# A change to a kernel

A Trainium2 kernel in raw Bass for eight cores. Each change is traced through the code before it is run; then its result is given, and at the end why.

## The reference

~~~python
import jax, jax.numpy as jnp
from jax import lax
import numpy as np
D_MODEL = 1024
BATCH = 8
SEQ = 4096
DEPTH = 1
MLSTM_HEADS = 4
MLSTM_DIM = D_MODEL
MLSTM_HEAD_DIM = MLSTM_DIM // MLSTM_HEADS
MLSTM_CHUNK = 64
CONV_WIDTH = 3
SGU_DIM = D_MODEL
SGU_GROUPS = 8
SGU_GROUP_DIM = SGU_DIM // SGU_GROUPS
SGU_CHUNK = 128
FF_DIM = 4 * D_MODEL
N_BRANCH = 2
N_GATE_ROWS = 4
F_BIAS_LO = 3.0
F_BIAS_HI = 6.0
EPS = 1e-6
IN_SIZES = (2 * MLSTM_DIM, MLSTM_DIM, MLSTM_DIM, SGU_DIM, SGU_DIM, N_BRANCH * D_MODEL, N_GATE_ROWS * MLSTM_HEADS)
D_IN = 2 * MLSTM_DIM + MLSTM_DIM + MLSTM_DIM + SGU_DIM + SGU_DIM + N_BRANCH * D_MODEL + N_GATE_ROWS * MLSTM_HEADS
kernel_name = 'hybrid_mlstm_sgu_block'
def rmsnorm(x, g):
    xf = x.astype(jnp.float32)
    y = xf * lax.rsqrt(jnp.mean(xf * xf, axis=-1, keepdims=True) + EPS)
    return (y * g.astype(jnp.float32)).astype(x.dtype)
def layernorm(x, g, b):
    xf = x.astype(jnp.float32)
    mu = jnp.mean(xf, axis=-1, keepdims=True)
    var = jnp.mean(jnp.square(xf - mu), axis=-1, keepdims=True)
    y = (xf - mu) * lax.rsqrt(var + EPS) * g.astype(jnp.float32) + b.astype(jnp.float32)
    return y.astype(x.dtype)
def modulate(h, shift, scale):
    return h * (1 + scale[:, None, :]) + shift[:, None, :]
def centred_conv(x, w, b):
    pad = CONV_WIDTH // 2
    S = x.shape[1]
    xp = jnp.pad(x, ((0, 0), (pad, pad), (0, 0)))
    y = b
    for j in range(CONV_WIDTH):
        y = y + xp[:, j:j + S, :] * w[j]
    return y
def mlstm_scan(q, k, v, li, lf):
    B, H, S, dk = q.shape
    dv = v.shape[-1]
    L = MLSTM_CHUNK
    NC = S // L
    def chunks(a):
        return jnp.moveaxis(a.reshape((B, H, NC, L) + a.shape[3:]), 2, 0)
    mask = jnp.tril(jnp.ones((L, L), dtype=bool))
    def step(carry, xs):
        C, n, m = carry
        qc, kc, vc, lic, lfc = xs
        b = jnp.cumsum(lfc, axis=-1)
        bL = b[..., -1]
        Dm = b[..., :, None] - b[..., None, :] + lic[..., None, :]
        Dm = jnp.where(mask, Dm, -jnp.inf)
        inter = b + m[..., None]
        m_t = jnp.maximum(inter, jnp.max(Dm, axis=-1))
        w_inter = jnp.exp(inter - m_t)
        P = jnp.exp(Dm - m_t[..., None]) * jnp.einsum('bhtd,bhsd->bhts', qc, kc)
        num = w_inter[..., None] * jnp.einsum('bhtd,bhde->bhte', qc, C) + jnp.einsum('bhts,bhse->bhte', P, vc)
        den = w_inter * jnp.einsum('bhtd,bhd->bht', qc, n) + jnp.sum(P, axis=-1)
        h = num / jnp.maximum(jnp.abs(den), jnp.exp(-m_t))[..., None]
        g = bL[..., None] - b + lic
        m_new = jnp.maximum(bL + m, jnp.max(g, axis=-1))
        wk = jnp.exp(g - m_new[..., None])[..., None] * kc
        decay = jnp.exp(bL + m - m_new)
        C_new = decay[..., None, None] * C + jnp.einsum('bhsd,bhse->bhde', wk, vc)
        n_new = decay[..., None] * n + jnp.sum(wk, axis=-2)
        return (C_new, n_new, m_new), h
    init = (jnp.zeros((B, H, dk, dv), jnp.float32),
            jnp.zeros((B, H, dk), jnp.float32),
            jnp.zeros((B, H), jnp.float32))
    _, hs = lax.scan(step, init, (chunks(q), chunks(k), chunks(v), chunks(li), chunks(lf)))
    return jnp.moveaxis(hs, 0, 2).reshape(B, H, S, dv)
def mlstm_bidirectional(q, k, v, gates):
    fwd = mlstm_scan(q, k, v, gates[0], jax.nn.log_sigmoid(gates[1]))
    flip = lambda a: jnp.flip(a, axis=2)
    bwd = mlstm_scan(flip(q), flip(k), flip(v), flip(gates[2]), flip(jax.nn.log_sigmoid(gates[3])))
    return fwd + flip(bwd)
def spatial_gating(u, v, ln_g, ln_b, w_s, b_s):
    B, S, _ = v.shape
    NC = S // SGU_CHUNK
    vn = layernorm(v, ln_g, ln_b).reshape(B, NC, SGU_CHUNK, SGU_GROUPS, SGU_GROUP_DIM)
    s = jnp.einsum('gpq,bnqgc->bnpgc', w_s, vn) + b_s.T[None, None, :, :, None]
    return u * s.reshape(B, S, SGU_DIM)
def hybrid_layer(x, mod, norm1_g, norm2_g, w_in, b_if, conv_w, conv_b, mh_g,
                 ln_v_g, ln_v_b, w_s, b_s, w_out, w1, w2):
    B, S, _ = x.shape
    H, dh = MLSTM_HEADS, MLSTM_HEAD_DIM
    sh1, sc1, g1, sh2, sc2, g2 = jnp.split(mod, 6, axis=-1)
    h = modulate(rmsnorm(x, norm1_g), sh1, sc1)
    z = h @ w_in
    cuts = []
    acc = 0
    for sz in IN_SIZES[:-1]:
        acc += sz
        cuts.append(acc)
    qk, v_a, o_a, u_b, v_b, mg_pre, if_pre = jnp.split(z, cuts, axis=-1)
    qk = jax.nn.silu(centred_conv(qk, conv_w, conv_b))
    q_a, k_a = jnp.split(qk, 2, axis=-1)
    def heads(a):
        return a.reshape(B, S, H, dh).transpose(0, 2, 1, 3).astype(jnp.float32)
    qh = heads(q_a) * (dh ** -0.5)
    kh = heads(k_a)
    vh = heads(v_a)
    gates = (if_pre.reshape(B, S, N_GATE_ROWS, H) + b_if).transpose(2, 0, 3, 1).astype(jnp.float32)
    hA = mlstm_bidirectional(qh, kh, vh, gates)
    hA = hA * lax.rsqrt(jnp.mean(hA * hA, axis=-1, keepdims=True) + EPS)
    hA = hA.transpose(0, 2, 1, 3).reshape(B, S, MLSTM_DIM) * mh_g.astype(jnp.float32)
    y_a = hA.astype(x.dtype) * jax.nn.sigmoid(o_a)
    y_b = spatial_gating(jax.nn.gelu(u_b, approximate=False), jax.nn.gelu(v_b, approximate=False),
                         ln_v_g, ln_v_b, w_s, b_s)
    gate_a, gate_b = jnp.split(jax.nn.sigmoid(mg_pre), 2, axis=-1)
    mix = gate_a * y_a + gate_b * y_b
    x = x + g1[:, None, :] * (mix @ w_out)
    h2 = modulate(rmsnorm(x, norm2_g), sh2, sc2)
    x = x + g2[:, None, :] * (jnp.square(jax.nn.relu(h2 @ w1)) @ w2)
    return x
def setup_inputs(seed: int = 0) -> dict:
    key = jax.random.key(seed)
    ks = jax.random.split(key, 20)
    D = D_MODEL
    H = MLSTM_HEADS
    nrm = jax.random.normal
    f32 = jnp.float32
    x = nrm(ks[0], (BATCH, SEQ, D), f32)
    c = nrm(ks[1], (BATCH, D), f32)
    w_ada = nrm(ks[2], (DEPTH, D, 6 * D), f32) * (0.5 * D ** -0.5)
    b_ada = 0.01 * nrm(ks[3], (DEPTH, 6 * D), f32)
    norm1_g = 1.0 + 0.01 * nrm(ks[4], (DEPTH, D), f32)
    norm2_g = 1.0 + 0.01 * nrm(ks[5], (DEPTH, D), f32)
    w_in = nrm(ks[6], (DEPTH, D, D_IN), f32) * D ** -0.5
    f_lin = jnp.linspace(F_BIAS_LO, F_BIAS_HI, H, dtype=f32)
    zeros_h = jnp.zeros((H,), f32)
    b_if = jnp.stack([zeros_h, f_lin, zeros_h, f_lin])[None] + 0.1 * nrm(ks[7], (DEPTH, N_GATE_ROWS, H), f32)
    conv_w = nrm(ks[8], (DEPTH, CONV_WIDTH, 2 * MLSTM_DIM), f32) * CONV_WIDTH ** -0.5
    conv_b = 0.01 * nrm(ks[9], (DEPTH, 2 * MLSTM_DIM), f32)
    mh_g = 1.0 + 0.01 * nrm(ks[10], (DEPTH, MLSTM_DIM), f32)
    ln_v_g = 1.0 + 0.01 * nrm(ks[11], (DEPTH, SGU_DIM), f32)
    ln_v_b = 0.01 * nrm(ks[12], (DEPTH, SGU_DIM), f32)
    w_s = nrm(ks[13], (DEPTH, SGU_GROUPS, SGU_CHUNK, SGU_CHUNK), f32) * SGU_CHUNK ** -0.5
    b_s = 1.0 + 0.1 * nrm(ks[14], (DEPTH, SGU_GROUPS, SGU_CHUNK), f32)
    w_out = nrm(ks[15], (DEPTH, D, D), f32) * D ** -0.5
    w1 = nrm(ks[16], (DEPTH, D, FF_DIM), f32) * D ** -0.5
    w2 = nrm(ks[17], (DEPTH, FF_DIM, D), f32) * FF_DIM ** -0.5
    normf_g = 1.0 + 0.01 * nrm(ks[18], (D,), f32)
    return {'x': x, 'c': c, 'w_ada': w_ada, 'b_ada': b_ada, 'norm1_g': norm1_g, 'norm2_g': norm2_g,
            'w_in': w_in, 'b_if': b_if, 'conv_w': conv_w, 'conv_b': conv_b, 'mh_g': mh_g,
            'ln_v_g': ln_v_g, 'ln_v_b': ln_v_b, 'w_s': w_s, 'b_s': b_s, 'w_out': w_out,
            'w1': w1, 'w2': w2, 'normf_g': normf_g}
def reference(x, c, w_ada, b_ada, norm1_g, norm2_g, w_in, b_if, conv_w, conv_b, mh_g,
              ln_v_g, ln_v_b, w_s, b_s, w_out, w1, w2, normf_g):
    c_act = jax.nn.silu(c)
    for l in range(DEPTH):
        mod = c_act @ w_ada[l] + b_ada[l]
        x = hybrid_layer(x, mod, norm1_g[l], norm2_g[l], w_in[l], b_if[l], conv_w[l], conv_b[l],
                         mh_g[l], ln_v_g[l], ln_v_b[l], w_s[l], b_s[l], w_out[l], w1[l], w2[l])
    return rmsnorm(x, normf_g)
~~~

## The kernel

This version passes the check below. Parts that the changes do not touch are left out, as marked.

~~~python
import numpy as np
import ml_dtypes
from contextlib import ExitStack
import concourse.bass as bass
import concourse.mybir as mybir
from concourse.bass_utils import run_bass_kernel_spmd
F32 = mybir.dt.float32
BF16 = mybir.dt.bfloat16
ALU = mybir.AluOpType
AF = mybir.ActivationFunctionType
D = 1024
S = 4096
# ... lines 13 to 29 left out
class Op:
    __slots__ = ("eng", "fn", "deps", "gid", "seg", "signal", "dsem", "dval", "count", "occ", "lat",
                 "pos", "fin", "nrem", "succ", "rdy", "waits", "is_bar", "line", "soft", "_excl", "rank")
SYNC_LAT = 0.35
class Sched:
    def __init__(self):
        self.all = []
        self.res = {}
# ... lines 38 to 41 left out
    def R(self, *key):
        r = self.res.get(key)
        if r is None:
            r = Res(key)
            self.res[key] = r
        return r
    def op(self, eng, fn, reads=(), writes=(), dsem=None, occ=0.3, lat=None, pace=()):
        o = Op()
        o.eng = eng
        o.fn = fn
# ... lines 52 to 69 left out
        def add(d, is_soft=False):
# ... lines 71 to 94 left out
        if dsem is not None:
            add(dsem.last, is_soft=True)
# ... lines 97 to 110 left out
    def alias(self, old, new):
        prev = []
        for key in old:
            r = self.R(*key)
            prev += ([r.lw] if r.lw is not None else []) + r.rd
        prev = list({o.gid: o for o in prev}.values())
        for key in new:
            r = self.R(*key)
            assert r.lw is None, key
            r.rd = list({o.gid: o for o in r.rd + prev}.values())
    def barrier(self):
        self.seg += 1
    def schedule(self):
# ... lines 124 to 129 left out
        for si, ops in enumerate(segs):
# ... lines 131 to 147 left out
            while left:
                best = None
                for e in ENGS:
# ... lines 151 to 156 left out
                    if best is None or st < best[0]:
                        best = (st, e)
# ... lines 159 to 165 left out
                if o.dsem is not None:
# ... lines 167 to 170 left out
                for sc in o.succ:
                    lat = 0.0 if (sc.eng == o.eng and o.dsem is None) else SYNC_LAT
# ... lines 173 to 177 left out
            for o in ops:
                if o.dsem is not None:
# ... lines 180 to 198 left out
        for e in ENGS:
            seen = {}
            for o in order[e]:
                need = {}
                for d in o.deps:
                    if d.gid in getattr(o, "soft", ()):
                        continue
                    if d.dsem is not None:
                        key, val = d.dsem, d.dval
                    else:
                        if d.eng == e and (e == "pe" or e == "sp" or d.gid in getattr(o, "soft", ())):
                            continue
                        key, val = d.eng, d.pos
# ... lines 212 to 216 left out
                for key, (val, d) in need.items():
                    seen[key] = val
                    if d.dsem is None:
                        d.signal = True
                    o.waits.append(d)
        for e in ENGS:
            c = 0
            for o in order[e]:
                if o.signal and o.dsem is None:
# ... lines 226 to 228 left out
def build_program(debug=False):
    nc = bass.Bass("TRN2", target_bir_lowering=False)
    SCH = Sched()
    R = SCH.R
    def din(name, shape, dt=F32):
        return nc.dram_tensor(name, list(shape), dt, kind="ExternalInput").ap()
# ... lines 235 to 265 left out
    wg_d = [nc.dram_tensor(f"wg{j}_d", [128, 8, 512], BF16, kind=sk).ap() for j in range(4)]
    mixa_d = nc.dram_tensor("mixa_d", [S, D], BF16, kind=sk).ap()
    w1_d = nc.dram_tensor("w1_d", [8, 128, 8, 512], BF16, kind=sk).ap()
    w2_d = nc.dram_tensor("w2_d", [8, 128, 4, 1024], BF16, kind=sk).ap()
    wo_d = nc.dram_tensor("wo_d", [2, 128, 8, 512], BF16, kind=sk).ap()
    es = ExitStack()
    with es:
        arena = es.enter_context(nc.sbuf_tensor("arena", [128, ARENA_WORDS], F32))
        ps_all = es.enter_context(nc.psum_tensor("ps", [128, 4096], F32))[:, :]
        banks = [ps_all[:, i * 512:(i + 1) * 512] for i in range(8)]
        esem = {e: es.enter_context(nc.semaphore(f"sem_{e}")) for e in ENGS}
        nsem = [0]
        def new_dsem():
            nsem[0] += 1
            return DSem(es.enter_context(nc.semaphore(f"dsem{nsem[0]}")))
        ptr = [0]
        regions = []
        def alloc(shape, dt=F32, res=(), at=None):
            n = 1
            for s_ in shape[1:]:
                n *= s_
            nb = (n * (4 if dt == F32 else 2) + 31) // 32 * 32
            if at is None:
                off = ptr[0]
                ptr[0] += nb
            else:
                off = at
            assert off + nb <= ARENA_WORDS * 4, ("arena overflow", off + nb)
            keys = [k if isinstance(k, tuple) else (k,) for k in res]
            old = []
            for r in regions:
                if r[0] < off + nb and off < r[1]:
                    assert r[2] and keys, ("no owner", shape, r)
                    old += r[2]
            regions.append((off, off + nb, keys))
            if old:
                SCH.alias(old, keys)
            ap = arena[:, off // 4:(off + nb) // 4]
            if dt != F32:
                ap = ap.bitcast(dt)
            ap = ap[:, 0:n]
            if len(shape) == 3:
                ap = ap.rearrange("p (a b) -> p a b", a=shape[1], b=shape[2])
            return ap
        def bank_bf(i):
            return banks[i][:, :].bitcast(BF16)
        def PB(i):
            return R("bank", i)
# ... lines 314 to 318 left out
        def E(eng, fn, reads=(), writes=(), occ=0.3):
            return SCH.op(eng, fn, reads, writes, occ=occ)
        def DMA(q, o_ap, i_ap, reads, writes, sem, pace=(), **kw):
            if q == "pool" and sem is None:
                sem = new_dsem()
            nbytes = nfree(o_ap) * o_ap.shape[0] * (4 if o_ap.dtype == F32 else 2)
            return SCH.op(q, lambda e, o_ap=o_ap, i_ap=i_ap, kw=kw: e.dma_start(out=o_ap, in_=i_ap, **kw),
                          reads, writes, dsem=sem, pace=pace, occ=0.4 if q == "sp" else 0.9, lat=3.0 + nbytes / (280e3 if q == 'sp' else 100e3))
        def MMG(items, reads, writes, share=1):
            def fn(e, items=items):
                ins = None
                for (o_, l_, r_, st, sp) in items:
                    ins = e.matmul(o_, l_, r_, start=st, stop=sp)
                return ins
            t = 0.0
            for (o_, l_, r_, st, sp) in items:
                t += max(64, nfree(r_)) * 0.000417 * (4 if l_.dtype == F32 else 1) + 0.0025
            t /= share
            return SCH.op("pe", fn, reads, writes, occ=t, lat=t + 0.15)
        def TRG(items, reads, writes):
            def fn(e, items=items):
                ins = None
                for (o_, i_) in items:
                    ins = e.transpose(o_, i_, ident)
                return ins
# ... lines 344 to 354 left out
        def TS(eng, o_, i_, s1, s2, op0, op1, reads, writes):
            t = vcost(eng, o_) if eng == "dve" else 0.2 + nfree(o_) * 0.0012
            if op1 is None:
                return E(eng, lambda e, o_=o_, i_=i_: e.tensor_scalar(o_, i_, s1, None, op0), reads, writes, t)
            return E(eng, lambda e, o_=o_, i_=i_: e.tensor_scalar(o_, i_, s1, s2, op0, op1), reads, writes, t)
        def TT(eng, o_, a_, b_, op, reads, writes):
            return E(eng, lambda e, o_=o_, a_=a_, b_=b_, op=op: e.tensor_tensor(o_, a_, b_, op), reads, writes,
                     0.6 if op == ALU.pow else vcost(eng, o_))
        def STT(o_, a_, sc, b_, op0, op1, reads, writes):
            return E("dve", lambda e, o_=o_, a_=a_, sc=sc, b_=b_, op0=op0, op1=op1:
                     e.scalar_tensor_tensor(o_, a_, sc, b_, op0, op1), reads, writes, vcost("dve", o_))
# ... lines 366 to 387 left out
        SCH.consts = [R("const", n) for n in range(len(consts))]
        def load_const(n):
            DMA("sp", consts[n][0], consts[n][1], [], [R("const", n)], new_dsem())
# ... lines 391 to 397 left out
        def hTt(kc, i):
            return hT4[:, i // 4, kc, (i % 4) * 128:(i % 4 + 1) * 128]
        base_persist = ptr[0]
        def RH(i):
            return R("hT", i)
# ... lines 403 to 427 left out
        xsem = [new_dsem() for _ in range(NXB)]
        xh = [alloc([128, D], BF16, [("xh", k)]) for k in range(2)]
        junk = alloc([128, D], BF16, ["junk"])
        base_b = ptr[0]
        wst = alloc([128, 8, 512], F32, ["wst"])
        wasem = [new_dsem() for _ in range(8)]
        wad = [hT[:, j * 4096:(j + 1) * 4096].bitcast(F32) for j in (3, 4, 5, 6, 7, 2)] + [wst.rearrange("p a b -> p (a b)")[:, j * 2048:(j + 1) * 2048] for j in range(2)]
        b2sem = [new_dsem() for _ in range(4)]
        rowsem = [new_dsem() for _ in range(4)]
# ... lines 437 to 444 left out
        xsem.extend([new_dsem() for _ in range(2)])
        def load_x(i):
            b_, r_ = xbf(i)
            DMA("sp", b_, x[i * 128:(i + 1) * 128, :], [], r_, xsem[i if i < 5 else (i - 5) % 3])
# ... lines 449 to 453 left out
        for kc in range(8):
# ... lines 455 to 457 left out
            DMA("sp", wad[wi], w_ada[kc * 128:(kc + 1) * 128, 0:2048], [], [R("wad", wi)], wasem[wi])
            if kc == 0:
                for j, src in enumerate((n1gb, lngb, lnbb)):
                    DMA("sp", gu[0][32 * j:32 * j + 1, :], src[0:1, :], [], [R("gu", 0, j % 2)] if j < 2 else [R("gr2")], rowsem[j])
                for j in range(4):
                    DMA("sp", bada[32 * j:32 * j + 1, :], b_ada[0:1, j * 512:(j + 1) * 512], [], [R("bada", j)], b2sem[j])
# ... lines 464 to 470 left out
        for j, dst, key in ((0, A1b, "A1b"), (1, lgs, "lgs"), (2, lbs, "lbs")):
# ... lines 472 to 477 left out
        for kc in range(1, 8):
            ada_mm(kc)
        def load_w(n):
            wi = (n + 1) % 5
            DMA("sp", wad[wi], w_vum[n // 4][:, (n % 4) * 2048:(n % 4 + 1) * 2048], [], [R("wad", wi)], wasem[wi])
# ... lines 483 to 513 left out
        def norm1_b(i):
            b_, r_ = xbf(i)
            k2 = i % 2
# ... lines 517 to 521 left out
        def norm1_t(i):
            k2 = i % 2
# ... lines 524 to 527 left out
        mxb_sem = [new_dsem() for _ in range(5)]
        head_casts = []
        for kind, h in (("q", 0), ("g", 0), ("q", 1), ("q", 2), ("g", 1), ("q", 3), ("g", 2), ("g", 3)):
            for j in range(3 if kind == "q" else 2):
                gs_ = new_dsem()
                for m in range(4):
                    head_casts.append((kind, h, j, m, gs_))
        def cast_next(after):
            if not head_casts:
                return False
            kind, h, j, m, gs_ = head_casts.pop(0)
# ... lines 539 to 546 left out
        wst_sem = new_dsem()
        def mod_load(n):
            c0 = 2048 + n * 512
            DMA("sp", wst, w_ada[:, c0:c0 + 512].rearrange("(kc p) n -> p kc n", p=128), [R("ss", 7 + 3 * n)], [R("wst")], wst_sem)
            for j in range(4):
                DMA("sp", bada[32 * j:32 * j + 1, 0:128], b_ada[0:1, c0 + j * 128:c0 + (j + 1) * 128], [], [R("bada", j)], b2sem[j])
# ... lines 553 to 622 left out
        def y_out(i):
# ... lines 624 to 627 left out
            DMA("sp", mix_d[i * 128:(i + 1) * 128, :], vn[k], [R("vn", k)], [RM(i)], mxb_sem[k])
# ... lines 629 to 758 left out
        wvi = gt["w"]
# ... lines 760 to 776 left out
        tg = [alloc([128, 512], F32, [("tg", k)]) for k in range(2)]
        mxo = [alloc([128, 256], BF16, [("mxo", k)]) for k in range(2)]
        assert ptr[0] <= base_b, (ptr[0], base_b)
        ptr[0] = ARENA_WORDS * 4 - 2048
        hs = [alloc([128, 256], F32, [("hs", k)]) for k in range(2)]
        ptr[0] = base_persist
        wqkv_sem = [new_dsem() for _ in range(3)]
# ... lines 784 to 786 left out
            Cbf[d_] = [alloc([128, 2, 258], BF16, [("Cbf", d_, p)]) for p in range(2)]
        hfo = [alloc([128, 256], F32, [("hfo", k)]) for k in range(2)]
        hfo_sem = [new_dsem() for _ in range(2)]
        hfi = [alloc([128, 256], F32, [("hfi", k)]) for k in range(3)]
        hfi_sem = [new_dsem() for _ in range(3)]
        y2 = [alloc([128, 256], F32, [("y2", k)]) for k in range(2)]
        mxo_sem = [new_dsem() for _ in range(2)]
        mhs = [alloc([128, 256], F32, [("mhs", k)]) for k in range(2)]
# ... lines 795 to 802 stand in the diff
        E("pool", lambda e: e.memset(halo, 0.0), [], [R("halo", c_) for c_ in range(4)])
        def RHF(hh_, i):
            return R("hf_d", hh_ % 2, i)
# ... lines 806 to 814 stand in the diff
        BV, BOG, BN, BD = 2, 3, {"F": 4, "B": 5}, 6
        qctr = [0]
        vctr = [0]
        def next_bv(h, b):
            vctr[0] += 1
            return BV if h > 1 or (h == 1 and b > 0) or vctr[0] % 2 else BOG
        def conv_w(h, ct):
            return (0 if ct < 2 else 8) + h * 2 + (ct % 2)
        def halo_part(h, p_):
            bv = next_bv(h, 0)
            for c_ in range(2):
                MMG([(banks[bv][:, c_ * 14:(c_ + 1) * 14].rearrange("p (b n) -> p b n", b=7), wqkv[p_][:, kc, c_ * 128:(c_ + 1) * 128],
                      hT[:, 511 + kc * 512:511 + kc * 512 + 28672].rearrange("p (b n) -> p b n", n=4096)[:, :, 0:3586:3585], kc == 0, kc == 7)
                     for kc in range(8)], [RH(i) for i in range(NT)] + [R("wqkv", p_)], [PB(bv)])
            zz = banks[bv][:, 0:28].rearrange("p (c b n) -> p c b n", c=2, b=7)
            for c_ in range(2):
                ct = 2 * p_ + c_
                cti = conv_w(h, ct)
                TS("dve", halo[:, ct, 1:8, 0], zz[:, c_, :, 0], cws[:, cti * 3:cti * 3 + 1], None, ALU.mult, None,
                   [PB(bv), RC], [R("halo", ct)])
                TS("dve", halo[:, ct, 0:7, 1], zz[:, c_, :, 1], cws[:, cti * 3 + 2:cti * 3 + 3], None, ALU.mult, None,
                   [PB(bv), RC], [R("halo", ct)])
        def prep_qk(h, b, ct):
            sl = slot_of[(h, b)]
            bk = BQ[qctr[0] % 2]
# ... lines 840 to 890 left out
        def prep_part(h, b, m):
# ... lines 892 to 898 left out
            elif m == 1:
                if b == 0:
                    halo_part(h, 1)
                prep_qk(h, b, 2)
                prep_v(h, b, 0)
            elif m == 2:
                prep_qk(h, b, 3)
                prep_v(h, b, 1)
# ... lines 907 to 919 stand in the diff
            rq = [R("q", sl, 0), R("q", sl, 1)]
            p = parity[dirn] % 2
            cb = Cbf[dirn][p]
            items = []
            if not first:
                items += [(banks[nb][:, 0:257], q[:, j, :], cb[:, j, 0:257], j == 0, False) for j in range(2)]
            items += [(banks[nb][:, 0:257], pS[dirn][k_][:, c_, :], v, first, True)]
            MMG(items, rq + [R("Cbf", dirn, p), R("P", dirn, k_), rv], [PB(nb)])
            if last:
                return
            MMG([(banks[BD + j][:, 0:257], ktS[sl][:, c_, j * 128:(j + 1) * 128], v, True, True) for j in range(2)],
                [R("kt", sl), rv], [PB(BD), PB(BD + 1)])
            dC = ps_all[:, BD * 512:(BD + 2) * 512].rearrange("p (a b) -> p a b", a=2)[:, :, 0:257]
            RCh = R("Chat", dirn)
            if first:
                E("dve", lambda e, o_=Chat[dirn], i_=dC: e.tensor_copy(o_, i_), [PB(BD), PB(BD + 1)], [RCh], 0.7)
            else:
                pi = i - 1 if dirn == "F" else i + 1
                sp_ = gsc["s" + dirn][:, pi * 4 + h:pi * 4 + h + 1]
                STT(Chat[dirn], Chat[dirn], sp_, dC, ALU.mult, ALU.add, [RCh, R("gsc", "s", gpart(pi)), PB(BD), PB(BD + 1)], [RCh])
            parity[dirn] += 1
            p = parity[dirn] % 2
            sc = gsc["s" + dirn][:, i * 4 + h:i * 4 + h + 1]
            if dirn == "F" or h == 3:
                ACTF(Cbf[dirn][p][:, :, 0:257], Chat[dirn], AF.Copy, [RCh, R("gsc", "s", gpart(i))], [R("Cbf", dirn, p)], scale=sc)
            else:
                TS("pool", Cbf[dirn][p][:, :, 0:257], Chat[dirn], sc, 1.0, ALU.mult, ALU.mult, [RCh, R("gsc", "s", gpart(i))], [R("Cbf", dirn, p)])
        pctr = [0]
        def chunk_pair(hF, iF, hB, iB):
            t = pctr[0]
            pctr[0] += 1
            k2 = t % 2
            so = (t % NSM) * 8
            RSM = R("sml", t % NSM)
            if hF is not None:
                recur("F", hF, iF)
            if hB is not None:
                bsl = slice(iB * 128, (iB + 1) * 128)
                k3 = t % 3
# ... lines 959 to 978 stand in the diff
                rb = [PB(BN["F"])]
                dn, rd = sml[:, so:so + 1], sml[:, so + 2:so + 3]
            else:
                b0 = BN["F"] * 512
                den, wvn = ps_all[:, b0 + 256:b0 + 256 + 513:512], wvi[:, aF:aB + 1:aB - aF]
                rb = [PB(BN["F"]), PB(BN["B"])]
                dn, rd = sml[:, so:so + 2], sml[:, so + 2:so + 4]
            STT(dn, den, -1.0, wvn, ALU.mult, ALU.max, rb + [R("gsc", "w", gpart(i_)) for i_ in (iF, iB) if i_ is not None], [RSM])
            STT(dn, den, 1.0, dn, ALU.mult, ALU.max, rb + [RSM], [RSM])
            E("dve", lambda e, o_=rd, i_=dn: e.reciprocal(o_, i_), [RSM], [RSM], 0.2)
            if hF is not None:
                fsl = slice(iF * 128, (iF + 1) * 128)
                if iF >= 30:
                    turn_f.append((hF, iF, so, RSM))
                else:
# ... lines 994 to 1001 stand in the diff
                RSTD(sml[:, so + 5:so + 6], sml[:, so + 6:so + 7], RS2, RS2)
                STT(mxo[k2], hs[k2], sml[:, so + 6:so + 7], y2[k2], ALU.mult, ALU.mult,
                    [R("hs", k2), RS2, R("y2", k2)], [R("mxo", k2)])
                DMA("sp", mixa_d[bsl, hB * 256:(hB + 1) * 256], mxo[k2], [R("mxo", k2)], [R("mixa_d", iB, hB)], mxo_sem[k2])
            while turn_f:
                hF_, iF_, so_, RSM_ = turn_f.pop()
                kd = (32 * (hF_ + 1) + 31 - iF_) % 3
                ACTF(hfi[kd], banks[BN["F"]][:, 0:256], AF.Copy, [PB(BN["F"]), RSM_], [R("hfi", kd)], scale=sml[:, so_ + 2:so_ + 3])
        turn_f = []
        casts = []
        for j in range(2):
            for m in range(2):
                casts.append((wo_d[j][64 * m:64 * m + 64].rearrange("p a b -> p (a b)"), w_out[j][64 * m:64 * m + 64], R("wo_d", j, m)))
        for j in range(8):
            for m in range(2):
                casts.append((w1_d[j][64 * m:64 * m + 64].rearrange("p a b -> p (a b)"), w1[j][64 * m:64 * m + 64], R("w1_d", j, m)))
            for m in range(2):
                casts.append((w2_d[j][64 * m:64 * m + 64].rearrange("p a b -> p (a b)"), w2[j][64 * m:64 * m + 64], R("w2_d", j, m)))
        blocks = [(h, b) for h in range(4) for b in range(8)]
        for m in range(4):
# ... lines 1022 to 1028 stand in the diff
                for m in range(4):
                    i = 4 * k + m
                    chunk_pair(hF if hF < 4 else None, i, hF - 1 if hF > 0 else None, NT - 1 - i)
                    if nxt < len(blocks):
                        prep_part(blocks[nxt][0], blocks[nxt][1], m)
                    pace = [R("sml", (pctr[0] - 1) % NSM)]
                    if not cast_next(pace) and pctr[0] % 2 and casts:
                        dst, src, rr = casts.pop(0)
                        DMA("pool", dst, src, [], [rr], None, pace=pace)
                if hF > 0:
# ... lines 1039 to 1044 stand in the diff
            for r in regions:
                if r[2] and all(k in keys for k in r[2]):
# ... lines 1047 to 1063 stand in the diff
                n *= q
            nu = (n * (4 if dt == F32 else 2) + 31) // 32
            best = None
            for o_ in range(base_ffn // 32, len(when) - nu + 1):
                m = max(when[o_:o_ + nu])
                if m < 99 and (best is None or m < best[0]):
                    best = (m, o_)
# ... lines 1071 to 1076 stand in the diff
        xg, h2T = [None, None], [None, None]
        w1s, w2s = [None] * 8, [None] * 8
        def place_w1(c, parts):
            w = 8 // parts
            pieces_ = [place([128, w, 512], BF16, [("w1s", c, m)]) for m in range(parts)]
            w1s[c] = [(pieces_[kc // w], kc % w, kc // w) for kc in range(8)]
            w1p[c] = pieces_
        def place_w2(c, parts):
            w = 4 // parts
            pieces_ = [place([128, w, 1024], BF16, [("w2s", c, m)]) for m in range(parts)]
            w2s[c] = [(pieces_[f // w], f % w, f // w) for f in range(4)]
            w2p[c] = pieces_
        w1p, w2p = [None] * 8, [None] * 8
        mxi = [place([128, D], BF16, [("mxi", s_)]) for s_ in range(2)]
        h2t = place([128, D], BF16, ["h2t"])
        xg[KG0] = [place([128, D], F32, [("xg", KG0, s_)]) for s_ in range(2)]
        mT = place([128, 8, 256], BF16, [("mT", s_) for s_ in range(2)])
        wos = [place([128, 8, 512], BF16, [("wos", hh)]) for hh in range(2)]
        g1s = place([128, D], F32, ["g1s"])
        tf = [place([128, D], F32, [("tf", s_, hh) for hh in range(2)]) for s_ in range(2)]
        h2T[KG0] = place([128, 8, 256], BF16, [("h2T", KG0, s_, kc) for s_ in range(2) for kc in range(8)])
# ... lines 1098 to 1110 stand in the diff
        place_w2(7, 4)
        place_w1(7, 4)
        xg_sem = [[new_dsem() for _ in range(2)] for _ in range(2)]
        mxi_sem = [new_dsem() for _ in range(2)]
        mai_sem = new_dsem()
        ob_sem = [new_dsem() for _ in range(2)]
        gsem = [new_dsem() for _ in range(5)]
        wosem = [new_dsem() for _ in range(2)]
        out_ops = []
        def load_group(g):
            kg = g % 2
            for s_ in range(2):
                i = 2 * g + s_
                ts_ = slice(i * 128, (i + 1) * 128)
                DMA("sp", mxi[s_], mix_d[ts_, :], [RM(i)], [R("mxi", s_)], mxi_sem[s_])
                DMA("sp", h2t, mixa_d[ts_, :], [R("mixa_d", i, hh_) for hh_ in range(4)], [R("h2t")], mai_sem)
                DMA("sp", xg[kg][s_], x[ts_, :], [], [R("xg", kg, s_)], xg_sem[kg][s_])
                TT("dve", mxi[s_], mxi[s_], h2t, ALU.add, [R("mxi", s_), R("h2t")], [R("mxi", s_)])
# ... lines 1129 to 1138 left out
        def resid(g, s_):
            kg = g % 2
            so = ((2 * g + s_) % 32) * 8
            RX = R("xg", kg, s_)
            TT("pool", xg[kg][s_], tf[s_], xg[kg][s_], ALU.add, [R("tf", s_, 0), R("tf", s_, 1), RX], [RX])
            ACTF(h2t, xg[kg][s_], AF.Square, [RX], [R("h2t"), R("s4", so)], accum_out=sm4[:, so:so + 1])
            TS("dve", sm4[:, so + 1:so + 2], sm4[:, so:so + 1], 1.0 / D, EPS, ALU.mult, ALU.add, [R("s4", so)], [R("v4", so)])
            RSTD(sm4[:, so + 1:so + 2], sm4[:, so + 2:so + 3], R("v4", so), R("r4", so))
            TS("dve", h2t, xg[kg][s_], sm4[:, so + 2:so + 3], None, ALU.mult, None, [RX, R("r4", so)], [R("h2t")])
# ... lines 1148 to 1151 left out
        def h2_ev(g, s_, kcs):
            kg = g % 2
            for kc in kcs:
                o_, i_ = h2T[kg][:, kc, s_ * 128:(s_ + 1) * 128], bank_bf(2)[:, kc * 128:(kc + 1) * 128]
                if kc < 4:
                    ACTF(o_, i_, AF.Identity, [PB(2), R("A2p"), R("B2p")], [R("h2T", kg, s_, kc)],
                         scale=A2p[:, kc:kc + 1], bias=B2p[:, kc:kc + 1])
                else:
                    TS("dve", o_, i_, A2p[:, kc:kc + 1], B2p[:, kc:kc + 1], ALU.mult, ALU.add,
# ... lines 1161 to 1182 stand in the diff
                cs = slice(hh * 512, (hh + 1) * 512)
                TT("dve", tf[0][:, cs], banks[4 + hh][:, :], g2s[:, cs], ALU.mult, [PB(4 + hh), R("g2s")], [R("tf", 0, hh)])
                ACTF(tf[1][:, cs], banks[6 + hh][:, :], AF.Copy, [PB(6 + hh)], [R("tf", 1, hh)])
        def final(g):
            kg = g % 2
            for s_ in range(2):
                i = 2 * g + s_
                ts_ = slice(i * 128, (i + 1) * 128)
                so = (i % 32) * 8
                RX = R("xg", kg, s_)
                rt = [R("tf", s_, 0), R("tf", s_, 1)]
                if s_ == 1:
                    TT("pool", tf[1], tf[1], g2s, ALU.mult, rt + [R("g2s")], rt)
                TT("pool", xg[kg][s_], tf[s_], xg[kg][s_], ALU.add, rt + [RX], [RX])
                ACTF(tf[s_], xg[kg][s_], AF.Square, [RX], rt + [R("s5", so)], accum_out=sm4[:, so + 3:so + 4])
                TS("dve", sm4[:, so + 4:so + 5], sm4[:, so + 3:so + 4], 1.0 / D, EPS, ALU.mult, ALU.add, [R("s5", so)], [R("v5", so)])
                RSTD(sm4[:, so + 4:so + 5], sm4[:, so + 5:so + 6], R("v5", so), R("r5", so))
                STT(tf[s_], xg[kg][s_], sm4[:, so + 5:so + 6], nfs, ALU.mult, ALU.mult,
                    [RX, R("r5", so), R("nfs")], rt)
                out_ops.append(DMA("sp", out[ts_, :], tf[s_], rt, [R("out", i)], ob_sem[s_]))
        def final_last(g, s_):
            kg = g % 2
            i = 2 * g + s_
            so = (i % 32) * 8
            X = xg[kg][s_]
            hv = [slice(hh * 512, (hh + 1) * 512) for hh in range(2)]
            for hh, cs in enumerate(hv):
                TT("dve", tf[s_][:, cs], banks[4 + 2 * s_ + hh][:, :], g2s[:, cs], ALU.mult, [PB(4 + 2 * s_ + hh), R("g2s")], [R("tf", s_, hh)])
                TT("dve" if s_ else "pool", X[:, cs], tf[s_][:, cs], X[:, cs], ALU.add, [R("tf", s_, hh), R("xg", kg, s_)], [R("xl", s_, hh)])
                ACTF(tf[s_][:, cs], X[:, cs], AF.Square, [R("xl", s_, hh)], [R("tf", s_, hh), R("s5", so, hh)],
                     accum_out=sm4[:, so + 3 + hh:so + 4 + hh])
            TS("dve", sm4[:, so + 6:so + 7], sm4[:, so + 3:so + 4], sm4[:, so + 4:so + 5], 1.0 / D, ALU.add, ALU.mult,
               [R("s5", so, 0), R("s5", so, 1)], [R("v5", so)])
            TS("dve", sm4[:, so + 6:so + 7], sm4[:, so + 6:so + 7], EPS, None, ALU.add, None, [R("v5", so)], [R("v5", so)])
            RSTD(sm4[:, so + 6:so + 7], sm4[:, so + 5:so + 6], R("v5", so), R("r5", so))
            for hh, cs in enumerate(hv):
                STT(tf[s_][:, cs], X[:, cs], sm4[:, so + 5:so + 6], nfs[:, cs], ALU.mult, ALU.mult,
                    [R("xl", s_, hh), R("r5", so), R("nfs")], [R("tf", s_, hh)])
                out_ops.append(DMA("sp", out[i * 128:(i + 1) * 128, cs], tf[s_][:, cs], [R("tf", s_, hh)], [R("out", i, hh)], (ob_sem, mxi_sem)[hh][s_]))
        g0 = order_g[0]
        load_group(g0)
        DMA("sp", wos[0], wo_d[0], [R("wo_d", 0, m) for m in range(2)], [R("wos", 0)], wosem[0])
        DMA("sp", wos[1], wo_d[1], [R("wo_d", 1, m) for m in range(2)], [R("wos", 1)], wosem[1])
        DMA("sp", g1s, mod_d[2048:3072].partition_broadcast(128), RMOD(0), [R("g1s")], gsem[0])
        DMA("sp", A2p, mod_d[4096:5120].rearrange("(c p) -> p c", p=128), RMOD(4), [R("A2p")], gsem[1],
            allow_slow_non_contiguous=True)
# ... lines 1229 to 1241 stand in the diff
            st = {1: [lambda: load_group(g)], 6: [lambda: mix_tr(g, 0)], 8: [lambda: mix_tr(g, 1)],
                  10: [lambda: mix_out(g, 0, 0)], 11: [lambda: mix_out(g, 0, 1)],
                  12: [lambda: resid(g, 0), lambda: mix_out(g, 1, 0)], 13: [lambda: mix_out(g, 1, 1)],
                  17: [lambda: h2_tr(g, 0), lambda: resid(g, 1)], 23: [lambda: h2_tr(g, 1)]}
            for s_ in range(2):
                for kc in range(0, 8, 2):
                    st.setdefault(17 + 6 * s_ + kc // 2, []).append(lambda s_=s_, kc=kc: h2_ev(g, s_, [kc, kc + 1]))
            return st
        mix_tr(g0, 0)
        mix_tr(g0, 1)
        mix_out(g0, 0, 0)
        mix_out(g0, 0, 1)
        resid(g0, 0)
        mix_out(g0, 1, 0)
        mix_out(g0, 1, 1)
        h2_tr(g0, 0)
        h2_ev(g0, 0, range(8))
# ... lines 1259 to 1271 stand in the diff
                if nx is not None or ft < 29:
                    ffn2(g, ft)
                elif ft == 31:
                    for s_ in range(2):
# ... lines 1276 to 1281 stand in the diff
                    fn()
            if nx is not None:
                evac(g)
        return finish(nc, SCH, esem, out_ops)
def finish(nc, SCH, esem, out_ops):
    order = SCH.schedule()
    def replay(e, h):
        for o in order[e]:
            for d in o.waits:
                if d.dsem is not None:
# ... lines 1292 to 1294 left out
            if o.fn is None:
# ... lines 1296 to 1298 left out
            ins = o.fn(h)
            if o.dsem is not None:
# ... lines 1301 to 1303 left out
    with nc.Block() as block:
        @block.tensor
        def _(h):
            replay("pe", h)
        @block.scalar
        def _(h):
            replay("act", h)
        @block.vector
        def _(h):
            replay("dve", h)
        @block.gpsimd
        def _(h):
            replay("pool", h)
        @block.sync
        def _(h):
# ... lines 1319 to 1362 left out
def kernel(**inputs):
# ... lines 1364 to 1366 left out
    res = run_bass_kernel_spmd(nc, in_maps, core_ids=list(range(8)))
    return np.stack([np.asarray(r["out"], dtype=np.float32) for r in res.results], axis=0)
~~~

## The check

Each version is built for the chip and then run in the instruction-level simulator with its race detector on. The run must end, and the outputs must be finite and agree with the reference within bounds. A version can fail by a data race, a semaphore race, a deadlock, NaN or inf, wrong values, a read of memory that it has not written, or a refusal by the build. The simulator fills memory that was never written with NaN and refuses most reads of bytes that still belong to an earlier tile.

## Change 1, to the kernel above

~~~diff
--- before.py
+++ after.py
@@ -795,8 +795,8 @@
         mhs_sem = [new_dsem() for _ in range(2)]
         NSM = 8
         sml = alloc([128, NSM * 8], F32, [(nm, m) for nm in ("sml", "sq") for m in range(NSM)])
-        wog = alloc([128, 8, 512], BF16, ["wog"])
-        wog_sem = new_dsem()
+        wogs = [alloc([128, 8, 512], BF16, ["wog"])]
+        wog_sem = [new_dsem() for _ in range(2)]
         for s_ in range(1, NS):
             slot_alloc(s_)
         assert ptr[0] <= base_a, (ptr[0], base_a)
@@ -806,9 +806,15 @@
         def load_qkv(h):
             for p_ in range(3):
                 DMA("sp", wqkv[p_], wq_d[h][p_], [R("wq_d", h, p_, m) for m in range(4)], [R("wqkv", p_)], wqkv_sem[p_])
+        def RW(h):
+            return R("wog2") if h == 3 else R("wog")
         def load_og(h):
-            DMA("sp", wog, wg_d[h], [R("wg_d", h, j, m) for j in range(2) for m in range(4)], [R("wog")], wog_sem)
+            if h == 3:
+                wogs.append(alloc([128, 8, 512], BF16, ["wog2"], at=base_b))
+            DMA("sp", wogs[h // 3], wg_d[h], [R("wg_d", h, j, m) for j in range(2) for m in range(4)], [RW(h)], wog_sem[h // 3])
             DMA("sp", mhs[h % 2], mhgb[:, h * 256:(h + 1) * 256], [], [R("mhs", h % 2)], mhs_sem[h % 2])
+            if h == 3:
+                TS("pool", mhs[1], mhs[1], 0.25, 1.0, ALU.mult, ALU.mult, [R("mhs", 1)], [R("mhs", 1)])
         free_slots = list(range(NS))
         slot_of = {}
         BQ = [0, 1]
@@ -907,13 +913,15 @@
             else:
                 prep_s(h, b)
         parity = {"F": 0, "B": 0}
+        def BNB(h, i):
+            return (4, 5)[i % 2] if h == 3 else 5
         def recur(dirn, h, i):
             b, c_ = i // 4, i % 4
             sl = slot_of[(h, b)]
             k_ = b % 2 if dirn == "F" else sl
             first = i == (0 if dirn == "F" else NT - 1)
             last = i == (NT - 1 if dirn == "F" else 0)
-            nb = BN[dirn]
+            nb = BNB(h, i) if dirn == "B" else BN["F"]
             q = qS[sl][:, :, c_ * 128:(c_ + 1) * 128]
             v = vS[dirn][k_][:, c_, 0:257]
             rv = R("v", dirn, k_, c_ // 2)
@@ -959,20 +967,24 @@
                 if iB < 30:
                     DMA("sp", hfi[k3], hf_d[hB % 2][bsl, :], [RHF(hB, iB)], [R("hfi", k3)], hfi_sem[k3])
                 recur("B", hB, iB)
-                MMG([(banks[BOG][:, 0:512], hTt(kc, iB), wog[:, kc, :], kc == 0, kc == 7) for kc in range(8)],
-                    [RH(iB), R("wog")], [PB(BOG)])
+                MMG([(banks[BOG][:, 0:512], hTt(kc, iB), wogs[hB // 3][:, kc, :], kc == 0, kc == 7) for kc in range(8)],
+                    [RH(iB), RW(hB)], [PB(BOG)])
                 RT = R("tg", k2)
                 ACTF(tg[k2], banks[BOG][:, 0:512], AF.Tanh, [PB(BOG)], [RT], scale=0.5)
-                TS("dve" if hF is None else "pool", tg[k2], tg[k2], 0.5, 0.5, ALU.mult, ALU.add, [RT], [RT])
-                TT("pool", y2[k2], tg[k2][:, 0:256], tg[k2][:, 256:512], ALU.mult, [RT], [R("y2", k2)])
-                TT("pool", y2[k2], y2[k2], mhs[hB % 2], ALU.mult, [R("y2", k2), R("mhs", hB % 2)], [R("y2", k2)])
+                if hF is None:
+                    STT(y2[k2], tg[k2][:, 0:256], 1.0, mhs[hB % 2], ALU.add, ALU.mult, [RT, R("mhs", hB % 2)], [R("y2", k2)])
+                    STT(y2[k2], tg[k2][:, 256:512], 1.0, y2[k2], ALU.add, ALU.mult, [RT, R("y2", k2)], [R("y2", k2)])
+                else:
+                    TS("pool", tg[k2], tg[k2], 0.5, 0.5, ALU.mult, ALU.add, [RT], [RT])
+                    TT("pool", y2[k2], tg[k2][:, 0:256], tg[k2][:, 256:512], ALU.mult, [RT], [R("y2", k2)])
+                    TT("pool", y2[k2], y2[k2], mhs[hB % 2], ALU.mult, [R("y2", k2), R("mhs", hB % 2)], [R("y2", k2)])
             iB = None if hB is None else iB
             iF = None if hF is None else iF
             aF = None if hF is None else iF * 4 + hF
             aB = None if hB is None else 128 + iB * 4 + hB
             if aF is None:
-                den, wvn, n_ = banks[BN["B"]][:, 256:257], wvi[:, aB:aB + 1], 1
-                rb = [PB(BN["B"])]
+                den, wvn, n_ = banks[BNB(hB, iB)][:, 256:257], wvi[:, aB:aB + 1], 1
+                rb = [PB(BNB(hB, iB))]
                 dn, rd = sml[:, so + 1:so + 2], sml[:, so + 3:so + 4]
             elif aB is None:
                 den, wvn, n_ = banks[BN["F"]][:, 256:257], wvi[:, aF:aF + 1], 1
@@ -994,8 +1006,9 @@
                     ACTF(hfo[k2], banks[BN["F"]][:, 0:256], AF.Copy, [PB(BN["F"]), RSM], [R("hfo", k2)], scale=sml[:, so + 2:so + 3])
                     DMA("sp", hf_d[hF % 2][fsl, :], hfo[k2], [R("hfo", k2)], [RHF(hF, iF)], hfo_sem[k2])
             if hB is not None:
-                STT(hs[k2], banks[BN["B"]][:, 0:256], sml[:, so + 3:so + 4], hfi[k3], ALU.mult, ALU.add,
-                    [PB(BN["B"]), RSM, R("hfi", k3)], [R("hs", k2)])
+                bn = 5 if hF is not None else BNB(hB, iB)
+                STT(hs[k2], banks[bn][:, 0:256], sml[:, so + 3:so + 4], hfi[k3], ALU.mult, ALU.add,
+                    [PB(bn), RSM, R("hfi", k3)], [R("hs", k2)])
                 RS2 = R("sq", t % NSM)
                 ACTF(mxo[k2], hs[k2], AF.Square, [R("hs", k2)], [R("mxo", k2), RS2], accum_out=sml[:, so + 4:so + 5])
                 TS("pool", sml[:, so + 5:so + 6], sml[:, so + 4:so + 5], 1.0 / 256.0, EPS, ALU.mult, ALU.add, [RS2], [RS2])
@@ -1022,7 +1035,7 @@
             prep_part(0, 0, m)
         gate_chain(1, BN["B"])
         for hF in range(5):
-            if 1 < hF:
+            if 1 < hF < 4:
                 load_og(hF - 1)
             for k in range(8):
                 nxt = hF * 8 + k + 1
@@ -1039,6 +1052,8 @@
                     free_slots.append(slot_of[(hF - 1, 7 - k)])
                 if nxt == 5:
                     load_og(0)
+                if nxt == 31:
+                    load_og(3)
         assert not casts and not head_casts
         when = [9] * (ARENA_WORDS // 8)
         def freed(keys, t):
@@ -1047,17 +1062,25 @@
                     for u in range(r[0] // 32, r[1] // 32):
                         when[u] = t
         now = {("wqkv", p_) for p_ in range(3)} | {("kT", k, j) for k in range(2) for j in range(2)} | {("acc", k) for k in range(3)}
+        now |= {("wog",)}
         now |= {("v", "F", k, j) for k in range(2) for j in range(2)} | {("P", "F", k) for k in range(2)}
         now |= {("Chat", "F"), ("Cbf", "F", 0), ("Cbf", "F", 1), ("hfo", 0), ("hfo", 1)} | {("halo", c_) for c_ in range(4)}
         for s_ in range(NS):
             now |= {("q", s_, 0), ("q", s_, 1), ("kt", s_), ("v", "B", s_, 0), ("v", "B", s_, 1), ("P", "B", s_)}
         freed(now, 0)
+        freed({("wog2",)}, 9)
         for k in range(8):
             s_ = slot_of[(3, 7 - k)]
             freed({("q", s_, 0), ("q", s_, 1), ("kt", s_), ("v", "B", s_, 0), ("v", "B", s_, 1), ("P", "B", s_)}, k + 1)
             freed({("hT", 4 * (7 - k) + j) for j in range(4)}, k + 1)
         for u in range(base_ffn // 32):
             when[u] = 99
+        placed, prange, late = [], {}, []
+        def late_load(key, fn):
+            if set(prange[key]) & set(fTu):
+                late.append((key, fn))
+            else:
+                fn()
         def place(shape, dt, res):
             n = 1
             for q in shape[1:]:
@@ -1071,6 +1094,8 @@
             assert best is not None, ("no room", shape)
             for u in range(best[1], best[1] + nu):
                 when[u] = 99
+            placed.append(range(best[1], best[1] + nu))
+            prange[res[0]] = placed[-1]
             return alloc(shape, dt, res, at=best[1] * 32)
         NG = S // 256
         KG0 = (NG - 1) % 2
@@ -1098,13 +1123,22 @@
         place_w1(0, 1)
         sq4 = [place([128, 256], F32, [("sq4", k)]) for k in range(3)]
         fT = [place([128, 256], BF16, [("fT", k)]) for k in range(4)]
+        place_w1(1, 1)
+        FD = 16
+        fTx = place([128, FD - 4, 256], BF16, [("fT", k) for k in range(4, FD)])
+        fTu = placed[-1]
+        place_w1(2, 1)
+        place_w1(3, 1)
         place_w2(0, 1)
         xg[1 - KG0] = [place([128, D], F32, [("xg", 1 - KG0, s_)]) for s_ in range(2)]
         h2T[1 - KG0] = place([128, 8, 256], BF16, [("h2T", 1 - KG0, s_, kc) for s_ in range(2) for kc in range(8)])
         for c in range(1, 6):
-            place_w1(c, 1)
+            if c > 3:
+                place_w1(c, 1)
             place_w2(c, 1)
         place_w1(6, 1)
+        for u in fTu:
+            when[u] = 50
         g2s = place([128, D], F32, ["g2s"])
         nfs = place([128, D], F32, ["nfs"])
         place_w2(6, 4)
@@ -1161,22 +1195,25 @@
                        [PB(2), R("A2p"), R("B2p")], [R("h2T", kg, s_, kc)])
         fctr = [0]
         order_g = list(range(NG - 1, -1, -1))
+        fTs = fT + [fTx[:, k, :] for k in range(FD - 4)]
+        def fring(g, ft):
+            return ft if g == order_g[0] and ft < FD else ft % 4
         def ffn1(g, ft):
             c3 = fctr[0] % 3
-            bk = (0, 1, 3)[c3] if fctr[0] >= 4 else fctr[0] % 2
+            bk = (0, 1, 3)[c3] if fctr[0] >= FD else fctr[0] % 2
             fctr[0] += 1
-            b4 = ft % 4
+            b4 = fring(g, ft)
             kg = g % 2
             MMG([(banks[bk][:, 0:256], w1s[ft // 4][kc][0][:, w1s[ft // 4][kc][1], (ft % 4) * 128:(ft % 4 + 1) * 128], h2T[kg][:, kc, :], kc == 0, kc == 7)
                  for kc in range(8)], [R("h2T", kg, s_, kc) for s_ in range(2) for kc in range(8)] + [R("w1s", ft // 4, m) for m in range(len(w1p[ft // 4]))], [PB(bk)])
             ACTF(sq4[c3], banks[bk][:, 0:256], AF.Square, [PB(bk)], [R("sq4", c3)])
-            STT(fT[b4], banks[bk][:, 0:256], 0.0, sq4[c3], ALU.is_gt, ALU.mult, [PB(bk), R("sq4", c3)], [R("fT", b4)])
+            STT(fTs[b4], banks[bk][:, 0:256], 0.0, sq4[c3], ALU.is_gt, ALU.mult, [PB(bk), R("sq4", c3)], [R("fT", b4)])
         def ffn2(g, ft, ss_=(0, 1)):
-            bk = ft % 4
+            bk = fring(g, ft)
             for s_ in ss_:
                 for hh in range(2):
                     ob_ = 4 + s_ * 2 + hh
-                    MMG([(banks[ob_][:, 0:512], fT[bk][:, s_ * 128:(s_ + 1) * 128], w2s[ft // 4][ft % 4][0][:, w2s[ft // 4][ft % 4][1], hh * 512:(hh + 1) * 512],
+                    MMG([(banks[ob_][:, 0:512], fTs[bk][:, s_ * 128:(s_ + 1) * 128], w2s[ft // 4][ft % 4][0][:, w2s[ft // 4][ft % 4][1], hh * 512:(hh + 1) * 512],
                           ft == 0, ft == 31)], [R("fT", bk), R("w2s", ft // 4, w2s[ft // 4][ft % 4][2])], [PB(ob_)])
         def evac(g):
             for hh in range(2):
@@ -1229,13 +1266,16 @@
         DMA("sp", B2p, mod_d[3072:4096].rearrange("(c p) -> p c", p=128), RMOD(2), [R("B2p")], gsem[2],
             allow_slow_non_contiguous=True)
         STT(A2p, A2p, 1.0, n2gs, ALU.add, ALU.mult, [R("A2p"), RC], [R("A2p")])
-        for c in range(8):
+        def load_w1(c):
             for m, p_ in enumerate(w1p[c]):
                 w = 8 // len(w1p[c])
-                DMA("sp", p_, w1_d[c][:, m * w:(m + 1) * w, :], [R("w1_d", c, m_) for m_ in range(2)], [R("w1s", c, m)], new_dsem())
+                late_load(("w1s", c, m), lambda m=m, p_=p_, w=w, sem=new_dsem(): DMA("sp", p_, w1_d[c][:, m * w:(m + 1) * w, :], [R("w1_d", c, m_) for m_ in range(2)], [R("w1s", c, m)], sem))
+        def load_w2(c):
             for m, p_ in enumerate(w2p[c]):
                 w = 4 // len(w2p[c])
-                DMA("sp", p_, w2_d[c][:, m * w:(m + 1) * w, :], [R("w2_d", c, m_) for m_ in range(2)], [R("w2s", c, m)], new_dsem())
+                late_load(("w2s", c, m), lambda m=m, p_=p_, w=w, sem=new_dsem(): DMA("sp", p_, w2_d[c][:, m * w:(m + 1) * w, :], [R("w2_d", c, m_) for m_ in range(2)], [R("w2s", c, m)], sem))
+        for kind, c in [(1, 0), (1, 1), (1, 2), (1, 3), (2, 0), (2, 1), (2, 2), (1, 4), (2, 3), (1, 5), (2, 4), (1, 6), (2, 5), (1, 7), (2, 6), (2, 7)]:
+            (load_w1 if kind == 1 else load_w2)(c)
         DMA("sp", g2s, mod_d[5120:6144].partition_broadcast(128), RMOD(6), [R("g2s")], gsem[3])
         DMA("sp", nfs, nfgb, [], [R("nfs")], gsem[4])
         def p4_steps(g):
@@ -1259,13 +1299,16 @@
         resid(g0, 1)
         h2_tr(g0, 1)
         h2_ev(g0, 1, range(8))
-        ffn1(g0, 0)
-        ffn1(g0, 1)
+        LA = 8
+        for ft in range(LA):
+            ffn1(g0, ft)
         for n, g in enumerate(order_g):
             nx = order_g[n + 1] if n + 1 < NG else None
             steps = p4_steps(nx) if nx is not None else {}
             for ft in range(32):
-                if ft + 2 < 32:
+                if n == 0 and ft + 2 < LA:
+                    pass
+                elif ft + 2 < 32:
                     ffn1(g, ft + 2)
                 elif nx is not None:
                     ffn1(nx, ft - 30)
@@ -1276,6 +1319,10 @@
                         for f_ in (29, 30, 31):
                             ffn2(g, f_, (s_,))
                         final_last(g, s_)
+                if n == 0 and ft == FD - 1:
+                    for key, fn in late:
+                        SCH.alias([("fT", k) for k in range(4, FD)], [key])
+                        fn()
                 if ft == 1 and n > 0:
                     final(order_g[n - 1])
                 for fn in steps.get(ft, []):
~~~

### Trace

1. The diff, hunk by hunk.
 - `wog` becomes the list `wogs`, and `wog_sem` has two entries.
 - `load_og(3)` allocates `wog2` (8*512*2 = 8192 B) at `base_b`, loads it on `wog_sem[1]`, and scales `mhs[1]` by 0.25 on pool.
 - `BNB` alternates head 3's backward recurrence between PSUM banks 4 and 5. `recur`, the denominator and the `hs` read follow it.
 - For `hF is None`, one TS and two TTs become two DVE `STT`s on `y2`.
 - The call for head 3 moves to `nxt == 31`.
 - The `when` map gains `wog` at 0 and `wog2` at 9. `placed`, `prange`, `late` and `late_load` are new.
 - `fTx` adds 12 fT slots. Its units are offered again at 50.
 - `fring`, `FD = 16` and `LA = 8` change slots and lookahead in the first FFN group. Loads are reordered, and late ones are issued at `ft == 15`.

2. Output-gate load order. `load_og(0)` is at nxt 5. `1 < hF < 4` gives hF=2 -> load_og(1) and hF=3 -> load_og(2). nxt = 31 is hF=3, k=6 (3*8+6+1). Head 3 is read as hB at hF=4, so the load precedes its first read. Indices: hB 0, 1, 2 give `wogs[0]` and key `wog`; hB 3 gives `wogs[1]` and `wog2`. The append happens once, before `wogs[1]` is used.

3. Does `mhs[1]` still serve another head at nxt 31? Head 1 read it at hF=2, and during hF=3 the reads are `mhs[2 % 2]` = `mhs[0]`. The DMA writes `R("mhs", 1)`, then TS reads and writes the same key, so the WAR, the RAW and the later read at hF=4 are all tracked. The TS is an SBUF-only operation on pool, so its memory is legal.

4. Does `wog2` at `base_b` land on live bytes? `wst` begins at `base_b` and spans 16384 B, so the 8192 B lie inside it. `tg` and `mxo` end at or below `base_b`. Other tenants, and the place of `wqkv`, are in lines left out. `alloc` collects every overlapped region's keys and calls `SCH.alias(old, keys)`, which orders the new writer behind every access issued so far. Only a tenant accessed again after nxt 31 would be harmed. At hF=3, k=6, the four `prep_part(blocks[31]...)` calls have just been issued, and for k=7 `nxt < len(blocks)` is false (32 < 32). So projection buffers have no later access. Re-marking with `freed({("wog2",)}, 9)` after `freed(now, 0)` fits an overlap with a tenant in `now`. Still live are, among others, `gsc` and `wvi`, whose positions are not printed; no printed line puts them there.

5. After `wog2`, FFN tiles may be placed over it. Its region was appended before any `place`, so `alloc` includes `wog2` among the old keys. The FFN write then waits for the head 3 gate matmuls. `wog` at 0 is only a placement hint; its region aliases likewise.

6. Arithmetic of the new gate. Old: (0.5a+0.5)(0.5b+0.5)*m, which is (a+1)(b+1)*m/4. New: the first STT gives (a+1)*(m/4), the second (b+1)*y2. These are equal. `hF is None` happens only at hF=4, where hB=3, and only head 3's `mhs` is scaled. Reads name `RT`, `mhs` and `y2`; the old TS write of `tg` is gone and nothing else reads `tg` scaled. All operands are full-partition SBUF tiles. In-place y2 between two DVE instructions is a same-engine RAW; the skip in the scheduler covers pe, sp and `soft` dependencies, and this is none of them, so a wait is recorded.

7. Banks. iB=31: bank 5, with `first` true, so the single value matmul has start=True. iB=30: bank 4, `j == 0` starts. iB=29: bank 5; iB=0: bank 4. The previous bank 4 user is the forward pass of head 3, including the `turn_f` copy for iF=30 and 31, issued inside the pair at hF=3 under `PB(4)`. The denominator uses `banks[BNB(hB, iB)]` with the matching `PB`, and so does the `hs` STT. With hF present hB is at most 2, so `BNB` is 5 and agrees with `bn = 5` and with the strided pair 4/5. Each group starts and ends within one MMG list, so no second start falls inside an open group. No bank conflict appears.

8. Ring slots in the first group. ft 0..15 use slots 0..15; ft 16, 17, 18 use slots 0, 1, 2. Before the loop, ffn1 0..7 are issued. At loop ft 0..5 `ft + 2 < 8` skips; ft=6 issues ffn1(8), ft=14 issues ffn1(16) on slot 0, whose reader ffn2(0) is long issued. ft=18 issues ffn1(20) on slot 0 after ffn2(16). At ft=30, ffn1(nx,0) takes slot 0; ffn2(28) precedes it. The last group keeps 29, 30, 31 in slots 1, 2, 3 until ft=31, and no further ffn1 is issued then. Every ft is produced exactly once.

9. `bk` uses banks 0/1 until fctr reaches 16, then bank 3 joins; `sq4` stays modulo 3. At the switch, fctr=16 gives c3=1 and bank 1, while fctr=15 used bank 1 as well. This is a WAR on `PB(1)`, tracked, and costs time only. ACT and DVE both read one bank, and DVE reads `sq4`, which ACT produced; that RAW separates their bank reads.

10. `fTx` units: 12*256*2 = 6144 B, 192 units. They are 99 from placement until the loop that sets 50, so nothing placed in between uses them; w1 0..6 and w2 0..5 cannot be late. Afterwards g2s, nfs and the 2048 B pieces of w2 6, w2 7 and w1 7 are placed. The search takes the smallest maximum, so 50 is taken only when no free run at 9 or below suffices.

11. Could `g2s` or `nfs` (4096 B each) fall there? Their DMAs are issued directly, not through `late_load`, and the fT writes for ft 4..15 were not issued when `alloc` aliased. That would lose data. They are placed first, ahead of 24 KiB of small pieces, of which at most three fit in 6144 B. At least 26 KiB of the 32 KiB therefore still has to lie in units at 9 or below. Whether a 4096 B run exists depends on unprinted offsets, but the shortage reaches the small pieces first. The residual risk is small, as is fragmentation leading to "no room".

12. Late pieces: key `("w2s", 6, m)`, `("w2s", 7, m)` or `("w1s", 7, m)`. At allocation alias adds the earlier tenants, and `lw` stays None. At n=0, ft=15, ffn2(15) has been issued, then `SCH.alias([("fT", k)...], [key])` adds all fT writers and readers, and the assert holds because the load comes only in `fn()`. First uses: w2s 6 at ffn2(24), w1s 7 at ffn1(28), issued at loop ft=26. Both are later. Straddling pieces are caught by the set intersection. After ft=15 no access names fT 4..15, because `fring` returns ft%4.

13. Closures: `m, p_, w, sem` are bound as defaults and `c` is the function argument, so deferral keeps the right values. `late_load` looks up `prange[res[0]]`, and each weight piece has exactly one key, so it is found. The load list names w1 and w2 0..7 once each. One semaphore is added; each weight load has its own. `fTs` has 4 + 12 entries, matching slots 0..15.

14. Deadlock: the SP stream's order is made by the scheduler from dependencies that all point backward in issue order, late loads included, so no cycle forms.

15. Weighing: no printed line yields a fault. The riskiest accesses are the late weight DMAs over `fTx`, closed by the second `SCH.alias` at ft=15, and `wog2` at `base_b`, closed by `alloc`'s alias after the last projection. What remains is placement: g2s or nfs on `fTx`, or a live tenant at `base_b`. The forecast is a pass.

Verdict before the run: it passes the check (chance of passing: 85 in 100).

### Result

The version passed the check. It also gave the right result on a Trainium2 chip.

## Why change 1 passed

A near version gave wrong values:

~~~text
output 0 (8, 4096, 1024): relative error 1.393e+00 (under 2e-2 is asked for); farthest at (2, 1559, 728): -14.429431915283203 for 2.495943784713745
~~~

From that version to this one:

~~~diff
--- before.py
+++ after.py
@@ -1076,5 +1076,10 @@
         for u in range(base_ffn // 32):
             when[u] = 99
-        placed = []
+        placed, prange, late = [], {}, []
+        def late_load(key, fn):
+            if set(prange[key]) & set(fTu):
+                late.append((key, fn))
+            else:
+                fn()
         def place(shape, dt, res):
             n = 1
@@ -1091,4 +1096,5 @@
                 when[u] = 99
             placed.append(range(best[1], best[1] + nu))
+            prange[res[0]] = placed[-1]
             return alloc(shape, dt, res, at=best[1] * 32)
         NG = S // 256
@@ -1264,9 +1270,9 @@
             for m, p_ in enumerate(w1p[c]):
                 w = 8 // len(w1p[c])
-                DMA("sp", p_, w1_d[c][:, m * w:(m + 1) * w, :], [R("w1_d", c, m_) for m_ in range(2)], [R("w1s", c, m)], new_dsem())
+                late_load(("w1s", c, m), lambda m=m, p_=p_, w=w, sem=new_dsem(): DMA("sp", p_, w1_d[c][:, m * w:(m + 1) * w, :], [R("w1_d", c, m_) for m_ in range(2)], [R("w1s", c, m)], sem))
         def load_w2(c):
             for m, p_ in enumerate(w2p[c]):
                 w = 4 // len(w2p[c])
-                DMA("sp", p_, w2_d[c][:, m * w:(m + 1) * w, :], [R("w2_d", c, m_) for m_ in range(2)], [R("w2s", c, m)], new_dsem())
+                late_load(("w2s", c, m), lambda m=m, p_=p_, w=w, sem=new_dsem(): DMA("sp", p_, w2_d[c][:, m * w:(m + 1) * w, :], [R("w2_d", c, m_) for m_ in range(2)], [R("w2s", c, m)], sem))
         for kind, c in [(1, 0), (1, 1), (1, 2), (1, 3), (2, 0), (2, 1), (2, 2), (1, 4), (2, 3), (1, 5), (2, 4), (1, 6), (2, 5), (1, 7), (2, 6), (2, 7)]:
             (load_w1 if kind == 1 else load_w2)(c)
@@ -1314,4 +1320,8 @@
                             ffn2(g, f_, (s_,))
                         final_last(g, s_)
+                if n == 0 and ft == FD - 1:
+                    for key, fn in late:
+                        SCH.alias([("fT", k) for k in range(4, FD)], [key])
+                        fn()
                 if ft == 1 and n > 0:
                     final(order_g[n - 1])
~~~

The placement code reopens the units of `fTx` (6144 B) with `when[u] = 50`, so small weight pieces can share bytes with fT slots 4 to 15. `alloc` calls `SCH.alias(old, keys)` while those slots have no recorded access of their own (only what earlier tenants handed on), so that alias gives a piece no dependency on the fT writes and reads. `late_load` therefore holds back any piece whose `prange` meets `fTu`. After `ft == FD - 1`, when `ffn2(g, 15)` has been issued, `SCH.alias([("fT", k) for k in range(4, FD)], [key])` copies the last writers and readers to the piece, and only then does `fn()` issue the DMA. Later, `fring` gives only slots 0 to 3. The first uses, `ffn2` of ft 24 and `ffn1` of ft 28, are issued afterwards.

The near version called those DMAs directly in the load list, before any `ffn1`. The dependency tracker goes by key, so it gave no dependency between the weight DMA and the fT writes in the same bytes. Its relative error of 1.393 fits weights overwritten by activations, and these weights would be reused by every later group. The message names no tile. Which pieces overlap `fTx` is likely some of w2 6, w2 7 and w1 7. The deciding rule comes from the code: `alias` copies only accesses already recorded.

The trace in hindsight. The forecast was right. Step 12 decided it: late pieces receive the fT accesses after ft 15 and are read only from ft 24 and 28 on. Step 10 correctly found who may share the 6144 B. Step 11 rests on unprinted offsets for `g2s` and `nfs`, and step 4 on left-out tenants at `base_b`; the pass settles both for this layout. The near run confirms that at least one weight piece really lands on `fTx`.

To carry over. When a tile is placed over one whose accesses are issued later in program order, check that the alias is taken, and the new load issued, after the old tile's last access, since an alias taken at allocation covers only earlier accesses.
